# Moving the S5 turn-back and the rotary add from GpSimd to VectorE

A Trainium2 kernel in raw Bass, reviewed for correctness before it was run.

## The reference

~~~python
import math
import jax
import jax.numpy as jnp
from jax import lax
import numpy as np
D_MODEL = 1024
BATCH = 1
SEQ = 256
DEPTH = 2
SSM_GROUP = 16
SSM_GROUPS = 32
SSM_WIDTH = SSM_GROUP * SSM_GROUPS
SSM_STATE = 64
N_HEADS = 8
HEAD_DIM = 64
V_DIM = 2 * HEAD_DIM
QK_WIDTH = N_HEADS * 2 * HEAD_DIM
ATTN_WIDTH = N_HEADS * V_DIM
Q_BLOCK = 128
ROPE_THETA = 10000.0
IN_COLS = SSM_WIDTH + 2 * QK_WIDTH + ATTN_WIDTH + 2 * D_MODEL
SPLITS = [SSM_WIDTH,
          SSM_WIDTH + QK_WIDTH,
          SSM_WIDTH + 2 * QK_WIDTH,
          SSM_WIDTH + 2 * QK_WIDTH + ATTN_WIDTH,
          SSM_WIDTH + 2 * QK_WIDTH + ATTN_WIDTH + D_MODEL]
D_FF = 2816
N_EXPERTS = 8
TOP_K = 2
N_DENSE = (DEPTH + 1) // 2
N_MOE = DEPTH // 2
EPS = 1e-6
SUBLN_EPS = 1e-5
kernel_name = 'hybrid_s5_diffattn_moe_trunk'
def rms_norm(x, g, eps=EPS):
    x32 = x.astype(jnp.float32)
    y = x32 * lax.rsqrt(jnp.mean(x32 * x32, axis=-1, keepdims=True) + eps)
    return (y * g.astype(jnp.float32)).astype(x.dtype)
def apply_rope(t, cos, sin):
    t32 = t.astype(jnp.float32)
    t1, t2 = jnp.split(t32, 2, axis=-1)
    rot = jnp.concatenate([-t2, t1], axis=-1)
    return (t32 * cos + rot * sin).astype(t.dtype)
def _complex_affine_combine(c1, c2):
    a1r, a1i, b1r, b1i = c1
    a2r, a2i, b2r, b2i = c2
    ar = a2r * a1r - a2i * a1i
    ai = a2r * a1i + a2i * a1r
    br = a2r * b1r - a2i * b1i + b2r
    bi = a2r * b1i + a2i * b1r + b2i
    return (ar, ai, br, bi)
def s5_branch(u, lam_re, lam_im, log_dt, b_re, b_im, c_re, c_im, d):
    f32 = jnp.float32
    bsz, s, _ = u.shape
    u32 = u.astype(f32).reshape(bsz, s, SSM_GROUPS, SSM_GROUP)
    lr = lam_re.astype(f32)
    li = lam_im.astype(f32)
    dt = jnp.exp(log_dt.astype(f32))[:, None]
    mag = jnp.exp(lr * dt)
    ar = mag * jnp.cos(li * dt)
    ai = mag * jnp.sin(li * dt)
    den = lr * lr + li * li
    nr = ar - 1.0
    ni = ai
    fr = (nr * lr + ni * li) / den
    fi = (ni * lr - nr * li) / den
    br = b_re.astype(f32)
    bi = b_im.astype(f32)
    bbr = fr[..., None] * br - fi[..., None] * bi
    bbi = fr[..., None] * bi + fi[..., None] * br
    bu_r = jnp.einsum('gpj,bsgj->bsgp', bbr, u32)
    bu_i = jnp.einsum('gpj,bsgj->bsgp', bbi, u32)
    a_r = jnp.broadcast_to(ar, (1, s) + ar.shape)
    a_i = jnp.broadcast_to(ai, (1, s) + ai.shape)
    _, _, st_r, st_i = lax.associative_scan(_complex_affine_combine, (a_r, a_i, bu_r, bu_i), axis=1)
    y = (jnp.einsum('gjp,bsgp->bsgj', c_re.astype(f32), st_r)
         - jnp.einsum('gjp,bsgp->bsgj', c_im.astype(f32), st_i)
         + d.astype(f32) * u32)
    return y.reshape(bsz, s, SSM_WIDTH).astype(u.dtype)
def diff_attention(q, k, v, lam):
    bsz, s = q.shape[0], q.shape[1]
    n_blk = s // Q_BLOCK
    scale = HEAD_DIM ** -0.5
    kpos = jnp.arange(s)
    neg = jnp.finfo(jnp.float32).min
    def one_block(i):
        qs = lax.dynamic_slice_in_dim(q, i * Q_BLOCK, Q_BLOCK, axis=1)
        sc = jnp.einsum('bqhcd,bkhcd->bhcqk', qs, k).astype(jnp.float32) * scale
        qpos = i * Q_BLOCK + jnp.arange(Q_BLOCK)
        mask = qpos[:, None] >= kpos[None, :]
        p = jax.nn.softmax(jnp.where(mask, sc, neg), axis=-1)
        w = p[:, :, 0] - lam * p[:, :, 1]
        return jnp.einsum('bhqk,bkhd->bqhd', w.astype(v.dtype), v)
    out = lax.map(one_block, jnp.arange(n_blk))
    return jnp.moveaxis(out, 0, 1).reshape(bsz, s, N_HEADS, V_DIM)
def swiglu(h, wg, wu, wd):
    return (jax.nn.silu(h @ wg) * (h @ wu)) @ wd
def moe_swiglu(h, router_w, wg, wu, wd):
    bsz, s, dm = h.shape
    hf = h.reshape(-1, dm)
    logits = hf.astype(jnp.float32) @ router_w.astype(jnp.float32)
    top_vals, top_idx = lax.top_k(logits, TOP_K)
    top_w = jax.nn.softmax(top_vals, axis=-1)
    gates = jnp.sum(jax.nn.one_hot(top_idx, N_EXPERTS, dtype=jnp.float32) * top_w[..., None], axis=1)
    gates = gates.astype(h.dtype)
    y = jnp.zeros_like(hf)
    for e in range(N_EXPERTS):
        y = y + gates[:, e:e + 1] * swiglu(hf, wg[e], wu[e], wd[e])
    return y.reshape(bsz, s, dm)
def setup_inputs(seed: int = 0) -> dict:
    key = jax.random.key(seed)
    ks = jax.random.split(key, 32)
    f32 = jnp.float32
    L, D, G, P, J = DEPTH, D_MODEL, SSM_GROUPS, SSM_STATE, SSM_GROUP
    def nrm(k, shape, std):
        return jax.random.normal(k, shape, f32) * std
    x = jax.random.normal(ks[0], (BATCH, SEQ, D), f32)
    positions = jnp.broadcast_to(jnp.arange(SEQ, dtype=jnp.int32), (BATCH, SEQ))
    mix_norm = 1.0 + nrm(ks[1], (L, D), 0.02)
    w_in = nrm(ks[2], (L, D, IN_COLS), D ** -0.5)
    ssm_lambda_re = -0.5 + nrm(ks[3], (L, G, P), 0.01)
    ssm_lambda_im = math.pi * jnp.arange(P, dtype=f32)[None, None, :] + nrm(ks[4], (L, G, P), 0.01)
    ssm_log_dt = jax.random.uniform(ks[5], (L, G), f32, math.log(1e-3), math.log(1e-1))
    ssm_b_re = nrm(ks[6], (L, G, P, J), (2.0 * J) ** -0.5)
    ssm_b_im = nrm(ks[7], (L, G, P, J), (2.0 * J) ** -0.5)
    ssm_c_re = nrm(ks[8], (L, G, J, P), (2.0 * P) ** -0.5 * 4.0)
    ssm_c_im = nrm(ks[9], (L, G, J, P), (2.0 * P) ** -0.5 * 4.0)
    ssm_d = nrm(ks[10], (L, G, J), 1.0)
    w_glu = nrm(ks[11], (L, SSM_WIDTH, SSM_WIDTH), SSM_WIDTH ** -0.5)
    b_glu = nrm(ks[12], (L, SSM_WIDTH), 0.01)
    lambda_q1 = nrm(ks[13], (L, HEAD_DIM), 0.1)
    lambda_k1 = nrm(ks[14], (L, HEAD_DIM), 0.1)
    lambda_q2 = nrm(ks[15], (L, HEAD_DIM), 0.1)
    lambda_k2 = nrm(ks[16], (L, HEAD_DIM), 0.1)
    subln = 1.0 + nrm(ks[17], (L, V_DIM), 0.02)
    w_proj_ssm = nrm(ks[18], (L, SSM_WIDTH, D), SSM_WIDTH ** -0.5)
    w_proj_attn = nrm(ks[19], (L, ATTN_WIDTH, D), ATTN_WIDTH ** -0.5)
    w_out = nrm(ks[20], (L, D, D), D ** -0.5)
    ffn_norm = 1.0 + nrm(ks[21], (L, D), 0.02)
    dense_w_gate = nrm(ks[22], (N_DENSE, D, D_FF), D ** -0.5)
    dense_w_up = nrm(ks[23], (N_DENSE, D, D_FF), D ** -0.5)
    dense_w_down = nrm(ks[24], (N_DENSE, D_FF, D), D_FF ** -0.5)
    router_w = nrm(ks[25], (N_MOE, D, N_EXPERTS), D ** -0.5)
    moe_w_gate = nrm(ks[26], (N_MOE, N_EXPERTS, D, D_FF), D ** -0.5)
    moe_w_up = nrm(ks[27], (N_MOE, N_EXPERTS, D, D_FF), D ** -0.5)
    moe_w_down = nrm(ks[28], (N_MOE, N_EXPERTS, D_FF, D), D_FF ** -0.5)
    final_norm = 1.0 + nrm(ks[29], (D,), 0.02)
    return {'x': x, 'positions': positions, 'mix_norm': mix_norm, 'w_in': w_in,
            'ssm_lambda_re': ssm_lambda_re, 'ssm_lambda_im': ssm_lambda_im, 'ssm_log_dt': ssm_log_dt,
            'ssm_b_re': ssm_b_re, 'ssm_b_im': ssm_b_im, 'ssm_c_re': ssm_c_re, 'ssm_c_im': ssm_c_im,
            'ssm_d': ssm_d, 'w_glu': w_glu, 'b_glu': b_glu,
            'lambda_q1': lambda_q1, 'lambda_k1': lambda_k1, 'lambda_q2': lambda_q2, 'lambda_k2': lambda_k2,
            'subln': subln, 'w_proj_ssm': w_proj_ssm, 'w_proj_attn': w_proj_attn, 'w_out': w_out,
            'ffn_norm': ffn_norm, 'dense_w_gate': dense_w_gate, 'dense_w_up': dense_w_up,
            'dense_w_down': dense_w_down, 'router_w': router_w, 'moe_w_gate': moe_w_gate,
            'moe_w_up': moe_w_up, 'moe_w_down': moe_w_down, 'final_norm': final_norm}
def reference(x, positions, mix_norm, w_in, ssm_lambda_re, ssm_lambda_im, ssm_log_dt,
              ssm_b_re, ssm_b_im, ssm_c_re, ssm_c_im, ssm_d, w_glu, b_glu,
              lambda_q1, lambda_k1, lambda_q2, lambda_k2, subln, w_proj_ssm, w_proj_attn, w_out,
              ffn_norm, dense_w_gate, dense_w_up, dense_w_down, router_w, moe_w_gate,
              moe_w_up, moe_w_down, final_norm):
    bsz, s, _ = x.shape
    f32 = jnp.float32
    inv_freq = ROPE_THETA ** (-jnp.arange(0, HEAD_DIM, 2, dtype=f32) / HEAD_DIM)
    ang = positions.astype(f32)[..., None] * inv_freq
    emb = jnp.concatenate([ang, ang], axis=-1)[:, :, None, None, :]
    cos = jnp.cos(emb)
    sin = jnp.sin(emb)
    for l in range(DEPTH):
        h = rms_norm(x, mix_norm[l])
        z = h @ w_in[l]
        u, q, k, v, g_ssm, g_attn = jnp.split(z, SPLITS, axis=-1)
        y_a = s5_branch(u, ssm_lambda_re[l], ssm_lambda_im[l], ssm_log_dt[l], ssm_b_re[l], ssm_b_im[l],
                        ssm_c_re[l], ssm_c_im[l], ssm_d[l])
        y_a = jax.nn.gelu(y_a)
        y_a = y_a * jax.nn.sigmoid(y_a @ w_glu[l] + b_glu[l])
        q = apply_rope(q.reshape(bsz, s, N_HEADS, 2, HEAD_DIM), cos, sin)
        k = apply_rope(k.reshape(bsz, s, N_HEADS, 2, HEAD_DIM), cos, sin)
        v = v.reshape(bsz, s, N_HEADS, V_DIM)
        lam_init = 0.8 - 0.6 * math.exp(-0.3 * l)
        lam = (jnp.exp(jnp.sum(lambda_q1[l].astype(f32) * lambda_k1[l].astype(f32)))
               - jnp.exp(jnp.sum(lambda_q2[l].astype(f32) * lambda_k2[l].astype(f32))) + lam_init)
        o = diff_attention(q, k, v, lam)
        o = rms_norm(o, subln[l], SUBLN_EPS) * (1.0 - lam_init)
        y_b = o.reshape(bsz, s, ATTN_WIDTH)
        m = jax.nn.sigmoid(g_ssm) * (y_a @ w_proj_ssm[l]) + jax.nn.sigmoid(g_attn) * (y_b @ w_proj_attn[l])
        x = x + m @ w_out[l]
        h = rms_norm(x, ffn_norm[l])
        if l % 2 == 0:
            i = l // 2
            f = swiglu(h, dense_w_gate[i], dense_w_up[i], dense_w_down[i])
        else:
            i = l // 2
            f = moe_swiglu(h, router_w[i], moe_w_gate[i], moe_w_up[i], moe_w_down[i])
        x = x + f
    return rms_norm(x, final_norm)
_drawn_inputs = setup_inputs
def setup_inputs(seed=0):
    import zlib
    import numpy as np
    out = dict(_drawn_inputs(seed))
    spreads = {}
    factors = {'ssm_lambda_re': 6.132, 'b_glu': 8.0, 'final_norm': 2.936}
    for name, (base, spread) in spreads.items():
        noise = np.random.default_rng([zlib.crc32(name.encode()), seed]).standard_normal(out[name].shape)
        drawn = base * np.exp(spread * noise) if base else spread * noise
        out[name] = jnp.asarray(drawn.astype(out[name].dtype))
    for name, factor in factors.items():
        out[name] = (out[name] * factor).astype(out[name].dtype)
    return out
~~~

## The kernel before

This version passed the check below.

Parts that the change does not touch are left out, as marked.

~~~python
import math
from contextlib import ExitStack
import numpy as np
import concourse.bass as bass
from concourse import mybir
F32 = mybir.dt.float32
F32R = mybir.dt.float32r
BF16 = mybir.dt.bfloat16
I32 = mybir.dt.int32
U32 = mybir.dt.uint32
ALU = mybir.AluOpType
ACT = mybir.ActivationFunctionType
AX_X = mybir.AxisListType.X
P = 128
SEQ, D, DEPTH = 256, 1024, 2
NT = SEQ // P
KD = D // P
GROUPS, GCH, STATE = 32, 16, 64
PAIRS = GROUPS * STATE // P
SSM_W = GROUPS * GCH
CT = SSM_W // P
CHUNKS = PAIRS // 2
HEADS, HD = 8, 64
SCALE = HD ** -0.5
FF, EXPERTS = 2816, 8
FB = 256
NJ = FF // FB
EPS, SUB_EPS = 1e-6, 1e-5
DOUBLINGS = [1 << n for n in range(8)]
PROLOGUE = 0
NEG = -1.0e30
MAX_ROUNDS = EXPERTS + 3
TWO_PI_HI, TWO_PI_MID = 6.28125, 0.0019350051879882812
TWO_PI_LO = 2 * math.pi - TWO_PI_HI - TWO_PI_MID
ROUND = 12582912.0
PI_IN = 3.1415925
SLOT = 2048
SEG = 33
NRAW, NW, AHEAD = 4, 3, 2
RAW_POS = [i % 4 if i < 24 else (i - 24) % 3 for i in range(SEG)]
RAW_USES = [RAW_POS.count(p) for p in range(NRAW)]
GROUP_BLOCK = 512
BLOCK_COUNT = 18
U_BLOCK, GLU, PS0, PA0, WO0 = 0, 11, 12, 13, 16
PAIR_OF = [0, 1, 0, 1, 0, 1, 0, 0, 0, 0, 0, 0, 0, 1, 0, 1, 0, 1]
LATE_SLOTS = [(11, 0, 1), (13, 0, 2), (12, 0, 1), (13, 1, 2), (14, 0, 1), (15, 0, 2), (15, 1, 2),
              (16, 0, 2), (17, 0, 2), (16, 1, 2), (17, 1, 2)]
EVAC_BY_ACT = {0, 5, 6, 7, 8, 9, 10, 11}
ACCA_L = 2 * len(EVAC_BY_ACT)
ACCV_L = 2 * (BLOCK_COUNT - len(EVAC_BY_ACT))
# ... lines 51 to 54 left out
GELU_FROM = {9: 0, 13: 1, 17: 2, 21: 3}
GELU_TO = {10: 0, 14: 1, 18: 2, 21: 3}
# ... lines 57 to 60 left out
FFN_SLOTS = [("g", 0), ("u", 0)]
# ... lines 62 to 64 left out
FFN_AT = {what: i for i, what in enumerate(FFN_SLOTS)}
ROUND_SLOTS = [("g", 0), ("u", 0), ("g", 1), ("u", 1)]
# ... lines 67 to 69 left out
ROUND_AT = {what: i for i, what in enumerate(ROUND_SLOTS)}
SCATTER_BANKS = [2, 3, 7, 2]
NR, RAHEAD = 5, 3
LOADED = NR + RAHEAD
ROUND_POS = [i % 5 if i < 25 else (i - 25) % 4 for i in range(SEG)]
ROUND_USES = [ROUND_POS.count(p) for p in range(NR)]
COLUMN_ARRAYS = [
# ... lines 77 to 84 left out
COL_AT = {n: sum(k for _, k, _ in COLUMN_ARRAYS[:i]) for i, (n, _, _) in enumerate(COLUMN_ARRAYS)}
COLUMNS = sum(k for _, k, _ in COLUMN_ARRAYS)
# ... lines 87 to 99 left out
def mixer_tail(s):
# ... lines 101 to 105 left out
    if 0 <= s - 2 < PAIRS:
        todo.append(("bu", s - 2))
    if s >= 6 and (s - 6) % 2 == 0 and (s - 6) // 2 < CHUNKS:
        todo.append(("y", (s - 6) // 2))
    if s in (27, 29):
        todo.append(("mT", (s - 27) // 2))
    return todo
TR = []
# ... lines 114 to 124 left out
TR_AT = {what: n for n, what in enumerate(TR)}
ROUND_TR = ["ST"] + [f"act{j}" for j in range(NJ - 1)] + ["hs0", f"act{NJ - 1}", "hs1"]
def trunk(nc, t):
    ctx = ExitStack()
    with ctx:
# ... lines 130 to 145 left out
        def sem(name):
            return ctx.enter_context(nc.semaphore(name))
        x = sb("x_tok", [P, NT, D])
        hTh = sb("hT_hi", [P, KD, SEQ], F32R)
        hTl = sb("hT_lo", [P, KD, SEQ], F32R)
        raw = sb("w_raw", [P, NRAW, SLOT])
        wh = sb("w_hi", [P, NW, SLOT], F32R)
# ... lines 153 to 192 left out
        a_tab = room(32768)
        a_rr, a_ri, a_sr, a_tt, a_t12 = room(4096), room(4096), room(4096), room(2048), room(2048)
        a_att = room(6144)
        qT = at("qT", [P, HEADS, SEQ], F32, a_q)
        kT = at("kT", [P, HEADS, SEQ], F32, a_k)
        v = at("v_tok", [P, NT, D], F32, a_v)
        outsq = at("square_out", [P, NT, D], F32, a_q)
        xn = at("x_normed", [P, NT, D], F32, a_v)
        uT = at("uT", [P, CT, SEQ], F32, a_u)
        ySh = at("yS_hi", [P, CT, SEQ], F32R, a_yh)
        ySl = at("yS_lo", [P, CT, SEQ], F32R, a_yl)
        tab = at("s5_turns", [P, PAIRS, 2, SEQ], F32, a_tab)
        gs = at("gate_ssm", [P, NT, D], F32, a_tab)
        ga = at("gate_attn", [P, NT, D], F32, a_tab + 8192)
        yBh = at("yB_hi", [P, KD, SEQ], F32R, a_tab + 16384)
        yBl = at("yB_lo", [P, KD, SEQ], F32R, a_tab + 24576)
        rr = at("s5_r_re", [P, 2, 2, SEQ], F32, a_rr)
        ri = at("s5_r_im", [P, 2, 2, SEQ], F32, a_ri)
        sr = at("s5_s_re", [P, 2, 2, SEQ], F32, a_sr)
        tt = at("s5_pool_tmp", [P, 2, SEQ], F32, a_tt)
        t12 = at("s5_dve_tmp", [P, 2, SEQ], F32, a_t12)
        tabt = at("turn_tmp_dve", [P, 8, P], F32, a_rr)
        tabp = at("turn_tmp_pool", [P, 8, P], F32, a_sr)
        gel = at("gelu_tmp", [P, CT, SEQ], F32, a_yl)
        gth = at("gelu_tanh", [P, CT, SEQ], F32, a_yh)
        glt = at("glu_tanh", [P, CT, SEQ], F32, a_rr)
        ropeA = at("rope_a", [P, 512], F32, a_att)
        ropeB = at("rope_b", [P, 512], F32, a_att + 2048)
        ropeC = at("rope_c", [P, 512], F32, a_att + 4096)
        prob = at("prob", [P, 2, 384], F32, a_att)
        wT = at("attn_wT", [P, 384], F32, a_att + 3072)
        osq = sb("o_square_out", [P, 256])
        osb = at("o_tok", [P, 256], F32, a_att + 4608)
        Bst = sb("s5_b", [P, 2, CT, P])
        Cre = sb("s5_c_re", [P, PAIRS, 32])
        Cin = sb("s5_c_nim", [P, PAIRS, 32])
        act_t = at("act_tok", [P, NT, FB], F32, a_q)
        sg = at("silu_g", [P, NT, FB], F32, a_q + 2048)
        aTh = at("actT_hi", [P, 2, SEQ], F32R, a_q + 4096)
        aTl = at("actT_lo", [P, 2, SEQ], F32R, a_q + 6144)
        hsh = at("hsT_hi", [P, KD, P], F32R, a_k)
        hsl = at("hsT_lo", [P, KD, P], F32R, a_k + 4096)
# ... lines 235 to 240 left out
        S = at("select", [P, NT, P], F32, a_att)
        ST = at("selectT", [P, SEQ], F32, a_att + 1024)
# ... lines 243 to 251 left out
        rwl = rt("router_w_lo", [P, KD, EXPERTS], F32R)
        lgT = rt("logits_by_expert", [P, SEQ])
        lg = rt("logits", [P, NT, 8])
        top = rt("top8", [P, NT, 8])
# ... lines 256 to 265 left out
        M = rt("chosen", [P, NT, 8])
# ... lines 267 to 306 left out
        Ctmp = at("s5_c_tmp", [P, 2, PAIRS, GCH], F32, a_att + 2048)
        assert here[0] <= nc.sbuf_usable_end, (here[0], nc.sbuf_usable_end)
        assert mp[0] <= a_tab + 8192 and sp_[0] <= a_k + 8192
        PS = ctx.enter_context(nc.psum_tensor("psum", [P, 8, 512], F32))
        def bank(b):
            return PS[:, b, :]
        s_raw = [sem(f"raw_landed{p}") for p in range(NR)]
        s_hi, s_lo, s_used = sem("w_hi_ready"), sem("w_lo_ready"), sem("w_used")
        s_x0, s_set, s_cols, s_c, s_b = sem("x_landed"), sem("rows_landed"), sem("columns_landed"), sem("c_landed"), sem("b_landed")
        s_gf, s_rw, s_out = sem("final_gain_landed"), sem("router_landed"), sem("out_stored")
        s_pool, s_dve, s_actc = sem("pool_step"), sem("dve_step"), sem("act_step")
        s_const = sem("constants_ready")
        s_ang, s_trig, s_dt = sem("angles_ready"), sem("trig_ready"), sem("dt_ready")
        s_tabp, s_prep = sem("turns_by_pool"), sem("c_scaled")
        s_ss, s_rstd, s_xn = sem("norm_sum"), sem("norm_rstd_ready"), sem("x_normed_ready")
        s_tr, s_thi, s_trf = sem("tr_written"), sem("tr_hi_taken"), sem("tr_free")
        s_acc, s_accA, s_accV = sem("acc_written"), sem("acc_taken_act"), sem("acc_taken_dve")
        s_rope = sem("roped")
        s_bu, s_buf, s_scan, s_rot = sem("bu_written"), sem("bu_taken"), sem("scanned"), sem("turned_back")
        s_yc, s_yv = sem("y_products"), sem("y_taken")
        s_gsq, s_gin, s_gth, s_yg, s_ygh, s_ygl = (sem("gelu_square"), sem("gelu_inner"), sem("gelu_tanh_ready"),
                                                   sem("gelu_ready"), sem("yS_hi_ready"), sem("yS_lo_ready"))
        s_sc, s_nb, s_ex, s_w = sem("scores_written"), sem("exp_bias_ready"), sem("exp_ready"), sem("attn_w_ready")
        s_osq, s_ors, s_on = sem("o_squared"), sem("o_rstd_ready"), sem("o_normed")
        s_m = sem("m_ready")
        s_gu, s_sg, s_act = sem("gate_up_written"), sem("silu_ready"), sem("act_ready")
        s_lg, s_route = sem("exp_second_ready"), sem("routed")
        s_M = sem("choices_ready")
        s_rwh, s_rwl = sem("router_w_hi_ready"), sem("router_w_lo_ready")
        s_S, s_ysb, s_scat, s_scatv = sem("select_ready"), sem("y_copied"), sem("scattered"), sem("scatter_taken")
        s_fin = sem("out_ready")
        R_TR = len(ROUND_TR)
        TR0 = len(TR)
        USED_MIX, USED_FFN = 15, 2 * NJ
        GU0 = NT * NJ
        def used(seg, i, r=None):
            if seg in (0, 2):
# ... lines 344 to 373 left out
        def act_split(act, seg, i, r=None, ahead=False):
            s, val = landed(seg, i, r)
            act.wait_ge(s, val + 16 * ROUND_USES[ROUND_POS[i]] if ahead else val)
            if seg == 3 and (r is not PROLOGUE):
                back = before_in(ROUND_POS, i)
                if ahead:
# ... lines 380 to 392 left out
        def dve_split(dve, seg, i, r=None, ahead=False):
            dve.wait_ge(s_hi, nslot(seg, i + (SEG + 1 if ahead else 1), r))
            h, l_ = split_of(seg, i)
            nc.vector.tensor_tensor(l_, raw_of(seg, i), h.bitcast(F32), ALU.subtract).then_inc(s_lo, 1)
        def split_ahead(split, eng, seg, i):
            if i + AHEAD < SEG:
# ... lines 399 to 493 left out
        def start_turns(e, own, l, p0, w):
            T = tab[:, p0:p0 + 8]
# ... lines 496 to 500 left out
        def double_turns(e, own, p0, w, tmp, n):
            T = tab[:, p0:p0 + 8]
            wr, wi = w[:, :, 0:1].to_broadcast([P, 8, n]), w[:, :, 1:2].to_broadcast([P, 8, n])
            er, ei = T[:, :, 0, 0:n], T[:, :, 1, 0:n]
            fr, fi = T[:, :, 0, n:2 * n], T[:, :, 1, n:2 * n]
            u = tmp[:, :, 0:n]
            own.do(e.tensor_tensor(fr, er, wr, ALU.mult))
            own.do(e.tensor_tensor(u, ei, wi, ALU.mult))
            own.do(e.tensor_tensor(fi, ei, wr, ALU.mult))
            own.settle()
            own.do(e.tensor_tensor(fr, fr, u, ALU.subtract))
            own.settle()
            own.do(e.tensor_tensor(u, er, wi, ALU.mult))
            own.do(e.tensor_tensor(w[:, :, 2:3], w[:, :, 0:1], w[:, :, 0:1], ALU.mult))
            own.do(e.tensor_tensor(w[:, :, 3:4], w[:, :, 1:2], w[:, :, 1:2], ALU.mult))
# ... lines 516 to 518 left out
            own.settle()
            own.do(e.tensor_tensor(w[:, :, 0:1], w[:, :, 2:3], w[:, :, 3:4], ALU.subtract))
            own.do(e.tensor_tensor(w[:, :, 1:2], w[:, :, 1:2], w[:, :, 1:2], ALU.add))
            own.settle()
        @block.gpsimd
        def _(pool):
            own = Own(pool, s_pool)
            own.do(nc.gpsimd.memset(ident[:, :], 0.0))
            own.do(nc.gpsimd.memset(maskb[:, :], 0.0))
            own.settle()
            own.do(nc.gpsimd.affine_select(out=ident[:, :], in_=ident[:, :], compare_op=ALU.not_equal, fill=1.0,
                                           base=0, pattern=[[-1, P]], channel_multiplier=1))
            own.do(nc.gpsimd.affine_select(out=maskb[:, :], in_=maskb[:, :], compare_op=ALU.is_ge, fill=NEG,
                                           base=0, pattern=[[-1, P]], channel_multiplier=1))
            own.do(nc.gpsimd.memset(mhalf[:, :], -0.5))
            own.settle()
            nc.gpsimd.tensor_copy(identb[:, :], ident[:, :]).then_inc(s_const, 1)
            def rms_power(n, m, src, dst, k, scale, eps, got, tell):
                pool.wait_ge(got, n)
                own.do(nc.gpsimd.tensor_scalar(m[:, 0:k], src[:, 0:k], scale, eps, ALU.mult, ALU.add))
                own.settle()
                nc.gpsimd.tensor_tensor(dst[:, 0:k], m[:, 0:k], mhalf[:, 0:k], ALU.pow).then_inc(tell, 1)
            rms_power(1, mean, stat, rstd, NT, 1.0 / D, EPS, s_ss, s_rstd)
            for l in range(DEPTH):
                pool.wait_ge(s_trig, 3)
                if l == 1:
                    pool.wait_ge(s_xn, 2)
                start_turns(nc.gpsimd, own, l, 8, wpowp)
                for n in DOUBLINGS:
                    double_turns(nc.gpsimd, own, 8, wpowp, tabp, n)
                nc.gpsimd.memset(wpowp[:, :, 2:3], 0.0).then_inc(s_tabp, 1)
                if l == 1:
                    rms_power(3, mean, stat, rstd, NT, 1.0 / D, EPS, s_ss, s_rstd)
                for s in range(SEG):
                    if 4 <= s < 12:
                        q = s % 2
                        pool.wait_ge(s_accV, ACCV_L * l + s - 3)
                        A = ropeA if q == 0 else ropeC
                        nc.gpsimd.tensor_tensor(A[:, :], A[:, :], ropeB[:, :], ALU.add).then_inc(s_rope, 1)
                    if s >= 5 and (s - 5) % 2 == 0 and (s - 5) // 2 < CHUNKS:
                        c = (s - 5) // 2
                        b = c % 2
                        pool.wait_ge(s_scan, CHUNKS * l + c + 1)
                        if c >= 2:
                            pool.wait_ge(s_yc, CHUNKS * l + c - 1)
                        er, ei = tab[:, 2 * c:2 * c + 2, 0, :], tab[:, 2 * c:2 * c + 2, 1, :]
                        own.do(nc.gpsimd.tensor_tensor(sr[:, b], er, rr[:, b], ALU.mult))
                        own.do(nc.gpsimd.tensor_tensor(tt[:, :, :], ei, ri[:, b], ALU.mult))
                        own.settle()
                        own.do(nc.gpsimd.tensor_tensor(ri[:, b], er, ri[:, b], ALU.mult))
                        own.do(nc.gpsimd.tensor_tensor(rr[:, b], ei, rr[:, b], ALU.mult))
                        own.do(nc.gpsimd.tensor_tensor(sr[:, b], sr[:, b], tt[:, :, :], ALU.subtract))
                        own.settle()
                        nc.gpsimd.tensor_tensor(ri[:, b], ri[:, b], rr[:, b], ALU.add).then_inc(s_rot, 1)
                    if 0 <= s - 17 < HEADS:
                        rms_power(HEADS * l + s - 16, oms, oss, ors, 2, 1.0 / P, SUB_EPS, s_osq, s_ors)
                rms_power(2 + 2 * l, mean, stat, rstd, NT, 1.0 / D, EPS, s_ss, s_rstd)
            own.do(nc.gpsimd.memset(below[:, :], 1.0))
            own.do(nc.gpsimd.iota(iotai[:, :], pattern=[[1, P]], base=0, channel_multiplier=0))
            own.settle()
            own.do(nc.gpsimd.memset(ones[:, :], 1.0))
            own.do(nc.gpsimd.tensor_copy(iota128[:, :], iotai[:, :]))
            own.do(nc.gpsimd.tensor_copy(iota8[:, :], iotai[:, 0:8]))
            nc.gpsimd.affine_select(out=below[:, :], in_=below[:, :], compare_op=ALU.is_gt, fill=0.0,
                                    base=0, pattern=[[1, P]], channel_multiplier=-1).then_inc(s_const, 1)
            rms_power(5, mean, stat, rstd, NT, 1.0 / D, EPS, s_ss, s_rstd)
        @block.scalar
        def _(act):
            own = Own(act, s_actc)
            act.dma_start(cols[:, :], t["columns"]).then_inc(s_cols, 16)
            act.dma_start(rows_[:, :], t["rows"].to_broadcast([P, 4 * DEPTH * HD + HD // 2])).then_inc(s_set, 16)
            act.dma_start(posi[:, :], t["positions"]).then_inc(s_set, 16)
# ... lines 591 to 605 left out
            NA = NT * 32
# ... lines 607 to 622 left out
            for l in range(DEPTH):
# ... lines 624 to 626 left out
                for s in range(SEG):
# ... lines 628 to 645 left out
                    if s in (16, 18, 20, 22):
                        b = 7 + (s - 16) // 2
                        dst = gs if b < 9 else ga
                        if s == 16:
                            act.wait_ge(s_rot, CHUNKS * l + 4)
                        for q in range(NT):
                            act.wait_ge(s_acc, 2 * (B0 + b) + q + 1)
                            nc.scalar.activation(dst[:, q, ((b - 7) % 2) * 512:((b - 7) % 2 + 1) * 512],
                                                 bank(q), ACT.Tanh, scale=0.5).then_inc(s_accA, 1)
                    if 0 <= s - 18 < HEADS:
                        h = s - 18
                        n = TR_AT[l, "oT", h]
                        act.wait_ge(s_tr, n + 1)
                        act.wait_ge(s_rot, CHUNKS * l + 5 + h // 4)
                        nc.scalar.activation(yBh[:, h, :], bank(4 + n % 2)[:, 0:256], ACT.Copy,
                                             scale=subg[:, l:l + 1]).then_inc(s_thi, 1)
# ... lines 662 to 703 left out
                    if s in (28, 30):
                        for g in (s - 28, s - 27):
                            n = TR_AT[l, "mT", g]
                            act.wait_ge(s_tr, n + 1)
                            nc.scalar.activation(hTh[:, 2 * g:2 * g + 2, :],
                                                 bank(4 + n % 2).rearrange("p (k n) -> p k n", k=2), ACT.Copy,
                                                 scale=0.5).then_inc(s_thi, 1)
                norm_sums(lambda q: act.wait_ge(s_accV, ACCV_L * (l + 1) - (NT - 1) + q))
                if l == 1:
                    act.dma_start(rw[:, :, :], t["router_w"].rearrange("(c p) e -> p c e", p=P)).then_inc(s_rw, 16)
# ... lines 714 to 784 left out
        def _(dve):
            own = Own(dve, s_dve)
            V = nc.vector
# ... lines 788 to 800 left out
            NA = NT * 32
# ... lines 802 to 826 left out
            def constants():
                dve.wait_ge(s_trig, 3)
                own.do(V.tensor_tensor(nlam[:, :], lame[:, 1], lame[:, 0], ALU.subtract))
                own.do(V.tensor_scalar(nsinT[:, :, :], sinT[:, :, :], -1.0, None, ALU.mult))
                own.do(V.tensor_scalar(bglu[:, :, :], bglu[:, :, :], 0.5, None, ALU.mult))
# ... lines 832 to 852 left out
                own.do(V.tensor_tensor(f(s5fr), f(s5fr), f(q4), ALU.add))
                own.do(V.tensor_tensor(f(s5fi), f(s5fi), f(q3), ALU.subtract))
                own.settle()
                own.do(V.tensor_tensor(f(s5fr), f(s5fr), f(dtt), ALU.mult))
                own.do(V.tensor_tensor(f(s5fi), f(s5fi), f(dtt), ALU.mult))
                own.settle()
            def scale_c(l):
# ... lines 860 to 865 left out
                for g in range(2):
                    a, b = slice(g * 64, g * 64 + 64), slice(g * 16, g * 16 + 16)
                    own.do(V.tensor_tensor(Cre[a, :, b], Ctmp[a, 0], Ctmp[a, 1], ALU.subtract))
                own.settle()
                own.do(V.tensor_tensor(Ctmp[:, 0], Craw[:, 0], fi, ALU.mult))
# ... lines 871 to 874 left out
                for g in range(2):
                    a, b = slice(g * 64, g * 64 + 64), slice(g * 16, g * 16 + 16)
                    i = V.tensor_tensor(Cin[a, :, b], Ctmp[a, 0], Ctmp[a, 1], ALU.subtract)
                    if g:
                        i.then_inc(s_prep, 1)
            thi = [0]
            def lo_of(dst, src, hi, scale, last=True):
                i = V.scalar_tensor_tensor(dst, src, scale, hi.bitcast(F32), ALU.mult, ALU.subtract)
                if last:
                    i.then_inc(s_trf, 1)
# ... lines 885 to 893 left out
            def rope(l, b, q):
                blk = BLOCK_COUNT * l + b
                dve.wait_ge(s_acc, 2 * blk + q + 1)
                if b > 1 and q == 0:
                    dve.wait_ge(s_tr, TR_AT[l, "qkT", 2 * (b - 1) + 1] + 1)
                if rp[0]:
                    dve.wait_ge(s_rope, rp[0])
                src = bank(2 * PAIR_OF[b] + q).rearrange("p (g h f) -> p g h f", g=8, h=2)
                A = ropeA if q == 0 else ropeC
                Av = A[:, :].rearrange("p (g h f) -> p g h f", g=8, h=2)
                Bv = ropeB[:, :].rearrange("p (g h f) -> p g h f", g=8, h=2)
                cs, sn, ns = cosT[:, q, :], sinT[:, q, :], nsinT[:, q, :]
                bc3 = lambda a: a.rearrange("p (g f) -> p g f", g=1).to_broadcast([P, 8, 32])
                own.do(V.tensor_tensor(Av[:, :, 0, :], src[:, :, 0, :], bc3(cs), ALU.mult))
                own.do(V.tensor_tensor(Av[:, :, 1, :], src[:, :, 1, :], bc3(cs), ALU.mult))
                own.do(V.tensor_tensor(Bv[:, :, 0, :], src[:, :, 1, :], bc3(ns), ALU.mult))
                V.tensor_tensor(Bv[:, :, 1, :], src[:, :, 0, :], bc3(sn), ALU.mult).then_inc(s_accV, 1)
                accv[0] += 1
                rp[0] += 1
            accv, rp = [0], [0]
            def out_block(l, b):
                pair, cs = PAIR_OF[b], slice(block_column(b), block_column(b) + 512)
                for q in range(NT):
                    dve.wait_ge(s_acc, 2 * (BLOCK_COUNT * l + b) + q + 1)
                    src = bank(2 * pair + q)
                    if b < WO0:
                        g_ = gs if b in (PS0, PS0 + 2) else ga
                        i = V.scalar_tensor_tensor(g_[:, q, cs], g_[:, q, cs], 1.0, src, ALU.add, ALU.mult)
                    else:
                        i = V.tensor_tensor(x[:, q, cs], x[:, q, cs], src, ALU.add)
                    i.then_inc(s_accV, 1)
                    accv[0] += 1
            def turns(ns):
                for n in ns:
                    double_turns(V, own, 0, wpow, tabt, n)
            constants()
            start_turns(V, own, 0, 0, wpow)
            turns(DOUBLINGS[:3])
            dve_split(dve, 0, 0)
            dve_split(dve, 0, 1)
            for l in range(DEPTH):
# ... lines 935 to 937 left out
                for s in range(SEG):
                    kt, ke = GELU_FROM.get(s), GELU_TO.get(s)
                    if kt is not None:
                        dve.wait_ge(s_yc, CHUNKS * l + 2 * kt + 2)
                        V.scalar_tensor_tensor(uT[:, kt, :], uT[:, kt, :], dskip[:, l, kt:kt + 1],
                                               bank(7)[:, (kt % 2) * 256:(kt % 2 + 1) * 256],
# ... lines 944 to 972 left out
                    if 0 <= s - 18 < HEADS:
# ... lines 974 to 976 left out
                        dve.wait_ge(s_thi, thi[0])
                        dve.wait_ge(s_rot, CHUNKS * l + 7 + h // 4)
                        lo_of(yBl[:, h, :], bank(4 + n % 2)[:, 0:256], yBh[:, h, :], subg[:, l:l + 1])
                    if 0 <= s - 16 < HEADS:
# ... lines 981 to 1004 left out
                    if ke is not None:
                        dve.wait_ge(s_ygh, (CT + 1) * l + ke + 1)
                        V.scalar_tensor_tensor(ySl[:, ke, :], uT[:, ke, :], 0.5, ySh[:, ke, :].bitcast(F32),
                                               ALU.mult, ALU.subtract).then_inc(s_ygl, 1)
                    if l == 0 and s < 3:
                        split_ahead(dve_split, dve, seg, s)
                    if l == 0 and s < 3:
                        turns(DOUBLINGS[(3, 6, 7)[s]:(6, 7, 8)[s]])
                    if 0 <= s - 3 < PAIRS:
                        p = s - 3
                        c, b = p // 2, (p // 2) % 2
                        dve.wait_ge(s_bu, PAIRS * l + p + 1)
                        if p == 8:
                            dve.wait_ge(s_tabp, l + 1)
                        if p % 2 == 0 and c >= 2:
                            dve.wait_ge(s_yc, CHUNKS * l + c - 1)
                        R_, I_ = rr[:, b, p % 2, :], ri[:, b, p % 2, :]
                        br, bi = bank(6)[:, 0:256], bank(6)[:, 256:512]
                        own.do(V.tensor_tensor(R_, br, tab[:, p, 0, :], ALU.mult))
                        own.do(V.tensor_tensor(t12[:, 0, :], bi, tab[:, p, 1, :], ALU.mult))
                        own.do(V.tensor_tensor(I_, bi, tab[:, p, 0, :], ALU.mult))
                        V.tensor_tensor(t12[:, 1, :], br, tab[:, p, 1, :], ALU.mult).then_inc(s_buf, 1)
                        dve.wait_ge(s_buf, PAIRS * l + p + 1)
                        own.do(V.tensor_tensor(R_, R_, t12[:, 0, :], ALU.add))
                        own.do(V.tensor_tensor(I_, I_, t12[:, 1, :], ALU.subtract))
                        own.settle()
                        m = s5m[:, l, p:p + 1].to_broadcast([P, SEQ])
                        own.do(V.tensor_tensor_scan(R_, m, R_, 0.0, ALU.mult, ALU.add))
                        i = V.tensor_tensor_scan(I_, m, I_, 0.0, ALU.mult, ALU.add)
                        if p % 2:
                            i.then_inc(s_scan, 1)
                        else:
                            own.do(i)
                    if l == 0 and s == 3:
                        scale_c(0)
                    if s in (4, 6, 8, 10):
                        rope(l, (s - 2) // 2, 0)
                    if s in (5, 7, 9, 11):
                        rope(l, (s - 3) // 2, 1)
                    if s == 23:
                        dve.wait_ge(s_accA, ACCA_L * (l + 1))
                        V.scalar_tensor_tensor(uT[:, :, :].rearrange("p c n -> p (c n)"), glt[:, :, :].rearrange("p c n -> p (c n)"), 1.0,
                                               uT[:, :, :].rearrange("p c n -> p (c n)"), ALU.add, ALU.mult).then_inc(s_yg, 1)
                        dve.wait_ge(s_ygh, (CT + 1) * (l + 1))
                        V.scalar_tensor_tensor(ySl[:, :, :].rearrange("p c n -> p (c n)"), uT[:, :, :].rearrange("p c n -> p (c n)"), 0.25,
                                               ySh[:, :, :].rearrange("p c n -> p (c n)").bitcast(F32), ALU.mult,
                                               ALU.subtract).then_inc(s_ygl, 1)
                    if l or s >= 3:
                        split_ahead(dve_split, dve, seg, s)
                    if s in (25, 26, 27, 29, 32):
                        out_block(l, {25: 12, 26: 13, 27: 14, 29: 15, 32: 16}[s])
                    if s in (26, 29):
                        cs = slice(0, 512) if s == 26 else slice(512, 1024)
                        dve.wait_ge(s_accV, accv[0])
                        for q in range(NT):
                            i = V.tensor_tensor(gs[:, q, cs], gs[:, q, cs], ga[:, q, cs], ALU.add)
# ... lines 1061 to 1071 left out
                if l == 0:
                    for j in range(NJ):
# ... lines 1074 to 1089 left out
                        V.tensor_tensor(aTl[:, :, :].rearrange("p k n -> p (k n)"), bank(4 + n % 2),
                                        aTh[:, :, :].rearrange("p k n -> p (k n)").bitcast(F32),
                                        ALU.subtract).then_inc(s_trf, 1)
                    for i in range(SEG - AHEAD, SEG):
                        split_ahead(dve_split, dve, 1, i)
# ... lines 1095 to 1102 left out
            dve.wait_ge(s_rwh, 1)
            V.tensor_tensor(rwl[:, :, :], rw[:, :, :], rwh[:, :, :].bitcast(F32), ALU.subtract).then_inc(s_rwl, 1)
            dve_split(dve, 3, 0, PROLOGUE)
            def select():
# ... lines 1107 to 1114 left out
            dve.wait_ge(s_tr, n + 1)
            V.tensor_copy(lgT[0:EXPERTS, :], bank(4 + n % 2)[0:EXPERTS, 0:SEQ]).then_inc(s_trf, 1)
            n = TR_AT[1, "logits", 0]
            dve.wait_ge(s_tr, n + 1)
# ... lines 1119 to 1126 left out
            own.do(V.tensor_copy(topf[:, :, :], topi[:, :, :]))
            V.tensor_tensor(ex2[:, :], top[:, :, 1], top[:, :, 0], ALU.subtract).then_inc(s_lg, 1)
            own.settle()
            dve.wait_ge(s_const, 2)
# ... lines 1131 to 1206 left out
            with dve.Fori(0, rounds) as r:
# ... lines 1208 to 1213 left out
                def act_lo(j):
                    b = hi_taken(f"act{j}")
                    V.tensor_tensor(bTl[:, j % 2].rearrange("p k n -> p (k n)"), b[:, 0:256],
                                    bTh[:, j % 2].rearrange("p k n -> p (k n)").bitcast(F32),
                                    ALU.subtract).then_inc(s_trf, 1)
                own.do(V.tensor_copy(gcol[:, :], gateR[:, :, bass.ds(r, 1)].rearrange("p t o -> p (t o)")))
                for i in range(SEG):
# ... lines 1221 to 1234 left out
                    if kind == "u":
                        if j and j < NJ - 1:
                            act_lo(j - 1)
                        dve.wait_ge(s_sg, r * NJ + (GU0 + j + 1))
# ... lines 1239 to 1259 left out
        def _(pe):
# ... lines 1261 to 1281 left out
            def between(l, todo):
                for what, h in todo:
# ... lines 1284 to 1314 left out
                    elif what == "qkT":
                        for q in range(NT):
                            b = tr_bank(TR_AT[l, "qkT", 2 * h + q])
                            pe.wait_ge(s_rope, 8 * l + 2 * (h - 1) + q + 1)
                            src = ropeA if q == 0 else ropeC
                            transposes(b, [src[:, k * P:(k + 1) * P] for k in range(4)])
                    elif what == "bu":
# ... lines 1322 to 1325 left out
                        if h or l:
                            pe.wait_ge(s_buf, PAIRS * l + h)
                        rows = slice(32 * q, 32 * q + 32)
                        mm(bank(6)[:, 0:256], Bst[rows, 0, kt, :], uT[rows, kt, :], start=True, stop=False)
                        mm(bank(6)[:, 256:512], Bst[rows, 1, kt, :], uT[rows, kt, :], start=False, stop=True).then_inc(s_bu, 1)
                    elif what == "y":
                        pe.wait_ge(s_rot, CHUNKS * l + h + 1)
                        kt = h // 2
                        if h == 0:
# ... lines 1335 to 1337 left out
                        for k in range(2):
                            p = 2 * h + k
                            q = p % 4
                            o = PS[32 * q:32 * q + 32, 7, (kt % 2) * 256:(kt % 2 + 1) * 256]
                            mm(o, Cre[:, p, :], sr[:, h % 2, k, :], start=True, stop=False)
                            i = mm(o, Cin[:, p, :], ri[:, h % 2, k, :], start=False, stop=True)
                        i.then_inc(s_yc, 1)
                    elif what == "mT":
                        pe.wait_ge(s_m, 2 * l + h + 1)
# ... lines 1347 to 1349 left out
            def acc_free(l, b, q=1):
                if b in EVAC_BY_ACT:
                    pe.wait_ge(s_accA, ACCA_L * l + 2 * sum(1 for k in range(b) if k in EVAC_BY_ACT) + q + 1)
                else:
                    pe.wait_ge(s_accV, ACCV_L * l + 2 * sum(1 for k in range(b) if k not in EVAC_BY_ACT) + q + 1)
            pe.wait_ge(s_const, 1)
            for l in range(DEPTH):
# ... lines 1357 to 1359 left out
                for s in range(SEG):
# ... lines 1361 to 1379 left out
                    H, L = parts(seg, s, 4)
                    if blk in (U_BLOCK, GLU):
                        ah, al = (hTh, hTl) if blk == U_BLOCK else (ySh, ySl)
                        for c in range(CT):
                            if c == 2:
                                if h == 0 and before:
                                    acc_free(l, before[-1], q=1)
                                between(l, mixer_mid(s))
                            o = bank(2 * pair + c // 2)[:, (c % 2) * 256:(c % 2 + 1) * 256]
                            for kk in range(4):
                                k = 4 * h + kk
                                cs = slice(c * P, (c + 1) * P)
                                i = mm3(o, H[:, kk, cs], L[:, kk, cs], ah[:, k, :], al[:, k, :],
                                        start=(k == 0 and c % 2 == 0), stop=(kk == 3 and h == nh - 1 and c % 2 == 1))
                            if h == nh - 1 and c % 2:
                                i.then_inc(s_acc, 1)
                            elif h < nh - 1 and c == CT - 1:
                                i.then_inc(s_used, 1)
                    else:
                        ah, al = ((ySh, ySl) if blk in (PS0, PS0 + 2) else (yBh, yBl) if blk in (PA0, PA0 + 2)
                                  else (hTh, hTl))
                        for q in range(NT):
                            if q:
                                if h == 0 and before:
                                    acc_free(l, before[-1], q=1)
                                between(l, mixer_mid(s))
                            o = bank(2 * pair + q)
                            for kk in range(4):
                                k = 4 * h + kk
                                tk = slice(q * P, (q + 1) * P)
                                i = mm3(o, ah[:, k, tk], al[:, k, tk], H[:, kk, :], L[:, kk, :],
                                        start=(k == 0), stop=(kk == 3 and h == nh - 1))
                            if h == nh - 1:
                                i.then_inc(s_acc, 1)
# ... lines 1414 to 1420 left out
                if l == 0:
# ... lines 1422 to 1425 left out
                    def gate_up2(j):
                        ig, iu = FFN_AT["g", j], FFN_AT["u", j]
                        for q in range(NT):
                            if q and j:
                                turn2(j - 1)
                            tk = slice(q * P, (q + 1) * P)
                            if j:
                                pe.wait_ge(s_act, NT * (j - 1) + q + 1)
                            for n, i_ in enumerate((ig, iu)):
                                if q == 0:
                                    pe.wait_ge(s_lo, nslot(1, i_) + 1)
                                H, L = parts(1, i_, KD)
                                for k in range(KD):
                                    if (j, q, n, k % 2) == (0, 0, 0, 0):
                                        pe.wait_ge(s_trf, TR_AT[0, "h2", k // 2] + 1)
                                    i = mm3(bank(6 + q)[:, n * FB:(n + 1) * FB], hTh[:, k, tk], hTl[:, k, tk],
                                            H[:, k, :], L[:, k, :], start=(k == 0 and n == 0), stop=(k == KD - 1 and n == 1))
                                if n == 0 and q == NT - 1:
                                    i.then_inc(s_used, 1)
                            i.then_inc(s_gu, 1)
                    gate_up2(0)
                    for j in range(NJ):
# ... lines 1448 to 1454 left out
                        H, L = parts(1, i_, 2)
# ... lines 1456 to 1494 left out
            with pe.Fori(0, rounds) as r:
                transposes(tr_bank_r(r, "ST"), [S[:, q, :] for q in range(NT)])
                pe.wait_ge(s_trf, r * R_TR + TR0)
                def up(i):
# ... lines 1499 to 1505 left out
                    H, L = parts(3, i, KD)
# ... lines 1507 to 1514 left out
                def down(i):
# ... lines 1516 to 1518 left out
                    H, L = parts(3, i, 2)
# ... lines 1520 to 1557 left out
INPUTS = {
# ... lines 1559 to 1573 left out
def kernel(**inputs):
# ... lines 1575 to 1579 left out
    for name, lay in INPUTS.items():
        a = np.ascontiguousarray(lay(given))
        arrays[f"in_{name}"] = a
        t[name] = nc.dram_tensor(f"in_{name}", a.shape, mybir.dt.from_np(a.dtype), kind="ExternalInput").ap()
    t["out"] = nc.dram_tensor("out_trunk", (SEQ, D), F32, kind="ExternalOutput").ap()
# ... lines 1585 to 1588 left out
~~~

## The change

The change takes two elementwise steps off GpSimd and gives them to VectorE: the final add of the rotary embedding, and the rotation of the scanned S5 states back by the turn tables. VectorE already produces the scanned states and the rotary products, so the handoff through `s_scan` disappears. `turn_back` runs straight after the second scan of each chunk, and the rotary add straight after its four products. `s_rope` and `s_rot` keep their counts, so TensorE and ScalarE wait as before.

~~~diff
--- before.py
+++ after.py
@@ -208,9 +208,9 @@
         yBl = at("yB_lo", [P, KD, SEQ], F32R, a_tab + 24576)
         rr = at("s5_r_re", [P, 2, 2, SEQ], F32, a_rr)
         ri = at("s5_r_im", [P, 2, 2, SEQ], F32, a_ri)
         sr = at("s5_s_re", [P, 2, 2, SEQ], F32, a_sr)
-        tt = at("s5_pool_tmp", [P, 2, SEQ], F32, a_tt)
+        tt = at("s5_back_tmp", [P, 2, SEQ], F32, a_tt)
         t12 = at("s5_dve_tmp", [P, 2, SEQ], F32, a_t12)
         tabt = at("turn_tmp_dve", [P, 8, P], F32, a_rr)
         tabp = at("turn_tmp_pool", [P, 8, P], F32, a_sr)
         gel = at("gelu_tmp", [P, CT, SEQ], F32, a_yl)
@@ -321,9 +321,9 @@
         s_ss, s_rstd, s_xn = sem("norm_sum"), sem("norm_rstd_ready"), sem("x_normed_ready")
         s_tr, s_thi, s_trf = sem("tr_written"), sem("tr_hi_taken"), sem("tr_free")
         s_acc, s_accA, s_accV = sem("acc_written"), sem("acc_taken_act"), sem("acc_taken_dve")
         s_rope = sem("roped")
-        s_bu, s_buf, s_scan, s_rot = sem("bu_written"), sem("bu_taken"), sem("scanned"), sem("turned_back")
+        s_bu, s_buf, s_rot = sem("bu_written"), sem("bu_taken"), sem("turned_back")
         s_yc, s_yv = sem("y_products"), sem("y_taken")
         s_gsq, s_gin, s_gth, s_yg, s_ygh, s_ygl = (sem("gelu_square"), sem("gelu_inner"), sem("gelu_tanh_ready"),
                                                    sem("gelu_ready"), sem("yS_hi_ready"), sem("yS_lo_ready"))
         s_sc, s_nb, s_ex, s_w = sem("scores_written"), sem("exp_bias_ready"), sem("exp_ready"), sem("attn_w_ready")
@@ -549,28 +549,8 @@
                 nc.gpsimd.memset(wpowp[:, :, 2:3], 0.0).then_inc(s_tabp, 1)
                 if l == 1:
                     rms_power(3, mean, stat, rstd, NT, 1.0 / D, EPS, s_ss, s_rstd)
                 for s in range(SEG):
-                    if 4 <= s < 12:
-                        q = s % 2
-                        pool.wait_ge(s_accV, ACCV_L * l + s - 3)
-                        A = ropeA if q == 0 else ropeC
-                        nc.gpsimd.tensor_tensor(A[:, :], A[:, :], ropeB[:, :], ALU.add).then_inc(s_rope, 1)
-                    if s >= 5 and (s - 5) % 2 == 0 and (s - 5) // 2 < CHUNKS:
-                        c = (s - 5) // 2
-                        b = c % 2
-                        pool.wait_ge(s_scan, CHUNKS * l + c + 1)
-                        if c >= 2:
-                            pool.wait_ge(s_yc, CHUNKS * l + c - 1)
-                        er, ei = tab[:, 2 * c:2 * c + 2, 0, :], tab[:, 2 * c:2 * c + 2, 1, :]
-                        own.do(nc.gpsimd.tensor_tensor(sr[:, b], er, rr[:, b], ALU.mult))
-                        own.do(nc.gpsimd.tensor_tensor(tt[:, :, :], ei, ri[:, b], ALU.mult))
-                        own.settle()
-                        own.do(nc.gpsimd.tensor_tensor(ri[:, b], er, ri[:, b], ALU.mult))
-                        own.do(nc.gpsimd.tensor_tensor(rr[:, b], ei, rr[:, b], ALU.mult))
-                        own.do(nc.gpsimd.tensor_tensor(sr[:, b], sr[:, b], tt[:, :, :], ALU.subtract))
-                        own.settle()
-                        nc.gpsimd.tensor_tensor(ri[:, b], ri[:, b], rr[:, b], ALU.add).then_inc(s_rot, 1)
                     if 0 <= s - 17 < HEADS:
                         rms_power(HEADS * l + s - 16, oms, oss, ors, 2, 1.0 / P, SUB_EPS, s_osq, s_ors)
                 rms_power(2 + 2 * l, mean, stat, rstd, NT, 1.0 / D, EPS, s_ss, s_rstd)
             own.do(nc.gpsimd.memset(below[:, :], 1.0))
@@ -908,10 +888,23 @@
                 own.do(V.tensor_tensor(Av[:, :, 1, :], src[:, :, 1, :], bc3(cs), ALU.mult))
                 own.do(V.tensor_tensor(Bv[:, :, 0, :], src[:, :, 1, :], bc3(ns), ALU.mult))
                 V.tensor_tensor(Bv[:, :, 1, :], src[:, :, 0, :], bc3(sn), ALU.mult).then_inc(s_accV, 1)
                 accv[0] += 1
+                own.settle()
+                dve.wait_ge(s_accV, accv[0])
+                V.tensor_tensor(A[:, :], A[:, :], ropeB[:, :], ALU.add).then_inc(s_rope, 1)
                 rp[0] += 1
             accv, rp = [0], [0]
+            def turn_back(c, b):
+                er, ei = tab[:, 2 * c:2 * c + 2, 0, :], tab[:, 2 * c:2 * c + 2, 1, :]
+                own.settle()
+                own.do(V.tensor_tensor(sr[:, b], er, rr[:, b], ALU.mult))
+                own.do(V.tensor_tensor(tt[:, :, :], ei, ri[:, b], ALU.mult))
+                own.do(V.tensor_tensor(ri[:, b], er, ri[:, b], ALU.mult))
+                own.do(V.tensor_tensor(rr[:, b], ei, rr[:, b], ALU.mult))
+                own.settle()
+                own.do(V.tensor_tensor(sr[:, b], sr[:, b], tt[:, :, :], ALU.subtract))
+                V.tensor_tensor(ri[:, b], ri[:, b], rr[:, b], ALU.add).then_inc(s_rot, 1)
             def out_block(l, b):
                 pair, cs = PAIR_OF[b], slice(block_column(b), block_column(b) + 512)
                 for q in range(NT):
                     dve.wait_ge(s_acc, 2 * (BLOCK_COUNT * l + b) + q + 1)
@@ -1029,13 +1022,11 @@
                         own.do(V.tensor_tensor(I_, I_, t12[:, 1, :], ALU.subtract))
                         own.settle()
                         m = s5m[:, l, p:p + 1].to_broadcast([P, SEQ])
                         own.do(V.tensor_tensor_scan(R_, m, R_, 0.0, ALU.mult, ALU.add))
-                        i = V.tensor_tensor_scan(I_, m, I_, 0.0, ALU.mult, ALU.add)
+                        own.do(V.tensor_tensor_scan(I_, m, I_, 0.0, ALU.mult, ALU.add))
                         if p % 2:
-                            i.then_inc(s_scan, 1)
-                        else:
-                            own.do(i)
+                            turn_back(c, b)
                     if l == 0 and s == 3:
                         scale_c(0)
                     if s in (4, 6, 8, 10):
                         rope(l, (s - 2) // 2, 0)
~~~

## The check

The check is the build for the chip, then a run in the instruction-level simulator with its race detector on. The run must end, and the outputs must be finite and agree with the reference within bounds. The ways it can end:

A. it passes
B. a data race: two accesses to the same memory (SBUF, PSUM or DRAM) that nothing orders, a PSUM bank conflict among them
C. a semaphore race: a wait that different increments can meet, or an increment or clear that is not ordered with a wait and can change what the wait sees
D. deadlock or hang: instructions wait on each other for ever, whether the build finds the cycle, the simulator stops, or the run times out
E. NaN or inf turns up in an output or on the way
F. wrong values: finite, but they differ from the reference by more than the check allows
G. a read of memory that was never written or still holds another tile's data, or an access out of bounds
H. the build refuses the kernel: no space, an operand or instruction that the hardware rules do not allow, or a check of the builder such as low-precision accumulation
I. the chip stops the program with an error

## The review, before the run

**Storage behind the moved writes (least trusted).** `sr` is not private memory. `sr = at("s5_s_re", [P, 2, 2, SEQ], F32, a_sr)` and `tabp = at("turn_tmp_pool", [P, 8, P], F32, a_sr)` start at the same address. Each takes 4096 bytes per partition: 2·2·256·4 and 8·128·4.

GpSimd uses `tabp` as the temporary `u` in `double_turns(nc.gpsimd, own, 8, wpowp, tabp, n)`. At n = 128 it covers the whole region.

Before, GpSimd wrote both. Its program ran all doublings first and only then entered the `s` loop that wrote `sr`, so program order plus `settle` protected the overlap. After the change VectorE writes `sr`, so a cross-engine wait is needed.

The only visible wait on the tables is `if p == 8: dve.wait_ge(s_tabp, l + 1)`, reached at s = 11. `turn_back` runs at odd p:
- chunk 0 at s = 4
- chunk 1 at s = 6
- chunk 2 at s = 8
- chunk 3 at s = 10

All four write `sr[:, b]` before that wait. `sr[:, 0]` is rows 0..3 of `tabp` and `sr[:, 1]` is rows 4..7.

In layer 0 nothing else orders the engines. GpSimd signals `s_rstd` through `rms_power(1, ...)` before it starts the tables, and its next signal is `s_tabp`. VectorE reaches p = 1 through `s_bu`, which depends on the normed x and not on the tables. GpSimd's doublings on pairs 8..15 can therefore still write and read `u` while VectorE stores `sr`. TensorE's reads of `sr` for y chunk 0 are unordered against them too.

In layer 1 the order holds by transitivity: `rms_power(3, ...)` follows the tables on GpSimd, and the mixer's norm needs that `s_rstd`. The start of those tables is held back by `pool.wait_ge(s_xn, 2)`, after layer 0's mixer. The fault is in layer 0.

**Other uses of the buffers.** `rr` shares bytes with `tabt`, but VectorE writes both, and in layer 0's `s` loop `turns` ends at s = 2. `tt` and `t12` share with nothing shown. Reuse of `sr[b]` and `ri[b]` against TensorE's y products is covered by VectorE's own `dve.wait_ge(s_yc, CHUNKS * l + c - 1)` at even p with c ≥ 2.

**Order inside `turn_back`.** The first `settle` covers the scans. The second covers the four products before the subtract and add.

The old `settle` between reading `ri` into `tt` and overwriting `ri` is gone, and likewise for `rr`. These are write-after-read on one in-order engine and probably accepted. If they are not, the result is the same class of fault.

`sr` is signalled only by the following `ri` add's `s_rot`. The old scan pair used the same pattern (R_ signalled by I_'s `s_scan`) and passed.

**Rotary add.** `own.settle()` covers three products and `dve.wait_ge(s_accV, accv[0])` covers the fourth. Increments of `s_accV` are 8 from `rope` and 12 from `out_block`, which gives 20 = `ACCV_L` per layer, all counted in `accv`. `ropeB` is reused only after `s_rope` reaches `rp[0]`. TensorE's `8 * l + 2 * (h - 1) + q + 1` still matches eight increments per layer.

**Deadlock.** `turn_back` adds no foreign wait. VectorE now waits on its own `s_rot`: at s = 18 it needs 7, and chunk 6 was done at s = 16. At s = 22 it needs 8, and chunk 7 was done at s = 18. TensorE's y chunk c at s = 6 + 2c needs the turn-back from s = 4 + 2c. No cycle.

**Shapes, space, numerics.** Operands and arithmetic are unchanged, everything is fp32 in SBUF, and no new allocation is made. `s_scan` has no remaining user in the visible code.

The `sr`/`tabp` overlap is open. A wait on `s_tabp` before the first `turn_back` would close it.

Chances: A 7%, B 86%, C 1%, D 2%, E 0.5%, F 2%, G 0.5%, H 1%, I 0%.

Forecast: B.

## The result

The version failed with a data race.

~~~text
RaceCondition: Single-core race (core 0)
WRITE(s5_s_re_97) without proper synchronization with prior op READ(turn_tmp_pool_101) which is Pool instruction #25, but this WRITE is only synchronized with Pool instructions through #13.
Prior Instruction I-988 :  PL TensorTensor wait:S[pool_step]>=17 out=[dt.float32@s5_turns_90_set+4353:[[8192, 128], [512, 8]]] in=[dt.float32@s5_turns_90_set+4353:[[8192, 128], [512, 8]], dt.float32@turn_tmp_pool_101_set:[[1024, 128], [128, 8]]] op=AluOpType.add  update:S[pool_step]++1
Current Instruction I-2748 : DVE TensorTensor wait:S[dve_step]>=152 out=[dt.float32@s5_s_re_97_set:[[1024, 128], [1, 512]]] in=[dt.float32@s5_turns_90_set:[[8192, 128], [512, 2], [1, 256]], dt.float32@s5_r_re_95_set:[[1024, 128], [1, 512]]] op=AluOpType.mult  update:S[dve_step]++1
~~~

## The repair

A later version passed the same check. Against the failing version:

~~~diff
--- before.py
+++ after.py
@@ -206,19 +206,19 @@
         ga = at("gate_attn", [P, NT, D], F32, a_tab + 8192)
         yBh = at("yB_hi", [P, KD, SEQ], F32R, a_tab + 16384)
         yBl = at("yB_lo", [P, KD, SEQ], F32R, a_tab + 24576)
         rr = at("s5_r_re", [P, 2, 2, SEQ], F32, a_rr)
         ri = at("s5_r_im", [P, 2, 2, SEQ], F32, a_ri)
         sr = at("s5_s_re", [P, 2, 2, SEQ], F32, a_sr)
         tt = at("s5_back_tmp", [P, 2, SEQ], F32, a_tt)
         t12 = at("s5_dve_tmp", [P, 2, SEQ], F32, a_t12)
         tabt = at("turn_tmp_dve", [P, 8, P], F32, a_rr)
-        tabp = at("turn_tmp_pool", [P, 8, P], F32, a_sr)
+        tabp = at("turn_tmp_pool", [P, 8, P], F32, a_yh)
         gel = at("gelu_tmp", [P, CT, SEQ], F32, a_yl)
         gth = at("gelu_tanh", [P, CT, SEQ], F32, a_yh)
         glt = at("glu_tanh", [P, CT, SEQ], F32, a_rr)
         ropeA = at("rope_a", [P, 512], F32, a_att)
         ropeB = at("rope_b", [P, 512], F32, a_att + 2048)
         ropeC = at("rope_c", [P, 512], F32, a_att + 4096)
         prob = at("prob", [P, 2, 384], F32, a_att)
         wT = at("attn_wT", [P, 384], F32, a_att + 3072)
         osq = sb("o_square_out", [P, 256])
@@ -645,18 +645,20 @@
                             i = nc.scalar.activation(osq[:, q * P:(q + 1) * P], osb[:, q * P:(q + 1) * P], ACT.Square,
                                                      accum_out=oss[:, q:q + 1])
                         i.then_inc(s_osq, 1)
                     kt, ke = GELU_FROM.get(s), GELU_TO.get(s)
                     if kt is not None:
                         act.wait_ge(s_yv, CT * l + kt + 1)
                         nc.scalar.activation(gel[:, kt, :], uT[:, kt, :], ACT.Square).then_inc(s_gsq, 1)
                     split_ahead(act_split, act, seg, s)
                     if kt is not None:
+                        if kt == 0:
+                            act.wait_ge(s_tabp, l + 1)
                         act.wait_ge(s_gin, CT * l + kt + 1)
                         nc.scalar.activation(gth[:, kt, :], gel[:, kt, :], ACT.Tanh, scale=math.sqrt(2 / math.pi)).then_inc(s_gth, 1)
                     if ke is not None:
                         act.wait_ge(s_yg, (CT + 1) * l + ke + 1)
                         nc.scalar.activation(ySh[:, ke, :], uT[:, ke, :], ACT.Copy, scale=0.5).then_inc(s_ygh, 1)
                     if s in (6, 8, 10, 12):
                         b = (s - 4) // 2
                         dst = qT if b < 3 else kT
                         for q in range(NT):
~~~

## Which parts matter

Each of these was run through the same check:

- only the part of the repair at lines 215 to 215 (from `tabp = at("turn_tmp_pool", [P, 8, P], F32, a_sr)`) of the failing version: failed with a data race ("RaceCondition: Single-core race (core 0) / WRITE(gelu_tanh_103) without proper synchronization with prior op READ(turn_tmp_pool_101) which is Pool instruction #25, but this WRITE is only synchronized with Pool instructions through #13. / Prior Instruction I-988 :  PL TensorTensor wait:S[pool_step]>=17 out=[dt.float32@s5_turns_90_set+4353:[[8192, 128], [512, 8]]] in=[dt.float32@s5_turns_90_set+4353:[[8192, 128], [512, 8]], dt.float32@turn_tmp_pool_101_set:[[1024, 128], [128, 8]]] op=AluOpType.add  update:S[pool_step]++1")
- only the part of the repair at lines 654 to 654 (from `act.wait_ge(s_gin, CT * l + kt + 1)`) of the failing version: failed with a data race, as before

## Why

**The cause.** Two tensors share one address: `sr = at("s5_s_re", [P, 2, 2, SEQ], F32, a_sr)` and `tabp = at("turn_tmp_pool", [P, 8, P], F32, a_sr)`. GpSimd uses `tabp` as the temporary `u` while it builds the turn tables of pairs 8 to 15.

Before the change GpSimd also wrote `sr`, later in its own program and after a `settle`, so the reuse was ordered inside one engine. The change moves the write to VectorE in `turn_back`, and in layer 0 nothing orders VectorE's first writes of `sr` after the tables. VectorE's wait `dve.wait_ge(s_tabp, l + 1)` stands under `if p == 8:`, which is s = 11, since p = s - 3. The first `turn_back` runs at p = 1, which is s = 4.

**Reading the message.** The prior instruction adds into `s5_turns` at element 4353 = 8·512 + 256 + 1. That is pair 8, imaginary part, column 1, so n = 1: the first doubling on GpSimd. Its input from `turn_tmp_pool` is column 0 of eight rows, at elements 0, 128, ..., 896.

The current instruction is VectorE's multiply into `sr`, 512 elements from offset 0, with the table also read from offset 0. That is `own.do(V.tensor_tensor(sr[:, b], er, rr[:, b], ALU.mult))` for c = 0, b = 0. Elements 0 to 511 are rows 0 to 3 of `tabp`, so four of the eight elements that GpSimd reads lie in the range that VectorE writes.

The message says that VectorE is ordered only after Pool instruction #13, while the read is #25. This fits the code: GpSimd's last shown signal to another engine before the tables is `s_rstd`, and the next is `s_tabp`. The tool's numbering cannot be mapped exactly to the printed lines.

**The repair.** It has two parts, and the runs show that both are needed.

- `tabp` moves to `a_yh`. `sr` then no longer shares bytes with GpSimd's temporary, and the reported pair is gone. Alone, this moves the race: `gth` and `ySh` live at `a_yh`, and the tool names a write of `gelu_tanh`, which the code shown does on ScalarE, against the same Pool instruction #25.
- `act.wait_ge(s_tabp, l + 1)` at kt = 0 puts ScalarE's first write of `gth` after the tables. The `memset` that increments `s_tabp` follows the last `own.settle()` of the doublings, so every use of `tabp` is over by then. The later writes of `gth` and the `ySh` writes shown come after that wait on ScalarE. Alone, this part fails as before, because it does not hold VectorE back at s = 4.

Together they cure the fault: one overlap is removed and the new one is ordered by a semaphore. Nothing is merely hidden from the checker. `GELU_FROM` puts kt = 0 at s = 9, so the wait sits at a later slot than VectorE's first `turn_back` and does not hold VectorE there.

The rotary add, the removal of `s_scan` and the settle dropped inside `turn_back` have nothing to do with it. The passing version keeps all three.

**Not settled.** Another cure may be to keep `tabp` at `a_sr` and wait on `s_tabp` in VectorE before the first `turn_back`; not run. It would hold VectorE at s = 4 instead of s = 11 until GpSimd has finished. No run shows what the values would have been with the race left in.

## On a chip

Harm is possible on a chip: VectorE's store can replace a value of `u` before GpSimd reads it and spoil a turn table, or a later write of `u` can overwrite `sr` before TensorE reads it. This rests on the code and on the Trainium skill, "Trainium Architecture — The Big Picture", which says that engines run in parallel, are ordered only through semaphores, and that unsynchronised access to the same memory is a real hazard. Whether the two would meet in time on silicon is not shown.

## The review in hindsight

The review was right in letter and in cause. The deciding step was to look up the address behind the moved write instead of its name: `sr` and `tabp` both sit at `a_sr`. It then asked which engine had written each before the change and which does so after it.

Counting the trips closed the case. `turn_back` for chunks 0 to 3 falls at s = 4, 6, 8 and 10, while VectorE's only wait on `s_tabp` in the code shown is at s = 11. The tool's operands name chunk 0, the first of these.

It also weighed the write-after-read settle dropped inside `turn_back` and judged its absence probably accepted; the passing version keeps it dropped. The cure it offered, a wait on `s_tabp` before the first `turn_back`, was not run; the repair moved the temporary instead.

## What to carry to other kernels

When work moves from one engine to another, list every buffer it reads or writes and look up what else shares any of its bytes. A reuse that was safe because one engine did both in program order with a `settle` between them needs a cross-engine wait once two engines do it. Count the trip at which the existing wait is reached against the trip of the first moved write. Moving a temporary onto other shared memory trades the overlap for that of its new neighbours, as the run of line 215 alone shows, so check those in the same way.
